# A change to a kernel

A Trainium2 kernel in raw Bass. Each change is traced through the code before it is run; then its result is given, and at the end why.

## The inputs

From the reference program:

~~~python
D_MODEL = 1024
BATCH = 1
SEQ = 1024
DEPTH = 1
DEC_BATCH = 8
DEC_SEQ = 4
PAST_LEN = 4096
PAGE_SIZE = 128
HEAD_DIM = 64
ATT_HEADS = 8
ATT_KV_HEADS = 2
ATT_REP = ATT_HEADS // ATT_KV_HEADS
CMP_BLOCK = 32
CMP_STRIDE = 16
CMP_HIDDEN = 64
SEL_BLOCK = 64
SEL_TOPN = 16
WINDOW = 512
SEL_Q_BLOCK = 64
WIN_Q_BLOCK = 128
N_BUCKETS = 32
MAX_DISTANCE = 128
SSD_HEADS = 8
SSD_HEAD_DIM = 64
SSD_GROUPS = 2
SSD_REP = SSD_HEADS // SSD_GROUPS
SSD_STATE = 64
SSD_CONV = 4
SSD_CHUNK = 128
D_ATT = ATT_HEADS * HEAD_DIM
D_SSD = SSD_HEADS * SSD_HEAD_DIM
D_MIX = D_ATT + D_SSD
D_KV = ATT_KV_HEADS * HEAD_DIM
D_CONV = D_SSD + 2 * SSD_GROUPS * SSD_STATE
D_FF = ((8 * D_MODEL // 3 + 255) // 256) * 256
OFF_KV = D_ATT
OFF_GATE = OFF_KV + 6 * D_KV
OFF_Z = OFF_GATE + 3 * ATT_HEADS
OFF_XBC = OFF_Z + D_SSD
OFF_DT = OFF_XBC + D_CONV
D_IN = OFF_DT + SSD_HEADS
RMS_EPS = 1e-6
SEL_FORCE = 1e30
kernel_name = 'hymba_nsa_ssd_step'
~~~

The reference program's inputs, by name, type and shape:

~~~text
x_prompt: float32 [1, 1024, 1024]
x_sample: float32 [8, 4, 1024]
cache_k_cmp: float32 [1, 320, 128, 2, 64]
cache_v_cmp: float32 [1, 320, 128, 2, 64]
cache_k_sel: float32 [1, 320, 128, 2, 64]
cache_v_sel: float32 [1, 320, 128, 2, 64]
cache_k_win: float32 [1, 8, 512, 2, 64]
cache_v_win: float32 [1, 8, 512, 2, 64]
state_conv: float32 [1, 8, 3, 768]
state_ssm: float32 [1, 8, 8, 64, 64]
page_table: int32 [8, 32]
norm_mix: float32 [1, 1024]
w_in: float32 [1, 1024, 2592]
q_norm: float32 [1, 64]
k_norm: float32 [1, 64]
cmp_pe: float32 [1, 2, 32, 64]
cmp_w1: float32 [1, 2, 32, 64, 64]
cmp_w2: float32 [1, 2, 64, 64]
rel_bias: float32 [32, 8]
conv_w: float32 [1, 4, 768]
conv_b: float32 [1, 768]
dt_bias: float32 [1, 8]
a_log: float32 [1, 8]
d_skip: float32 [1, 8]
ssd_norm: float32 [1, 512]
w_out: float32 [1, 1024, 1024]
norm_ffn: float32 [1, 1024]
w_gate: float32 [1, 1024, 2816]
w_up: float32 [1, 1024, 2816]
w_down: float32 [1, 2816, 1024]
~~~

## The kernel

This version passes the check below. Parts that the changes do not touch are left out, as marked.

~~~python
import math
from collections import deque, namedtuple
from contextlib import ExitStack, contextmanager
import numpy as np
import concourse.bass as bass
from concourse import mybir
from concourse.alu_op_type import AluOpType as ALU
ACT = mybir.ActivationFunctionType
AX = mybir.AxisListType
F32 = mybir.dt.float32
U32 = mybir.dt.uint32
I32 = mybir.dt.int32
P = 128
DM, SEQ, DB, DS, PAST, PAGE = 1024, 1024, 8, 4, 4096, 128
HD, NH, NG, REP = 64, 8, 2, 4
CSTRIDE, CHID, SELB, TOPN, WIN = 16, 64, 64, 15, 512
NBUCK, MAXDIST = 32, 128
DKV = NG * HD
DATT, DSSD, DCONV = NH * HD, 512, 768
# ... lines 20 to 27 left out
NT = SEQ // P
NS = DB * DS
KT = DM // P
TOK = SEQ + NS
PER = 4
B4 = 4
BIASW = 384
F32R = mybir.dt.float32r
HI, LO = 0, 1
# ... lines 37 to 60 left out
    at, out = 0, []
# ... lines 62 to 65 left out
    return np.concatenate(out, axis=1)
# ... lines 67 to 90 left out
def stage(nc, names):
    with ExitStack() as ctx:
        found = {}
        nums = []
        for name in names.split():
            count = 1
            if "*" in name:
                name, count = name.split("*")
            sems = [ctx.enter_context(nc.semaphore(f"{name}_{i}")) for i in range(int(count))]
            nums += [x.num for x in sems]
            found[name] = sems[0] if count == 1 else sems
        yield named(**found)
        with nc.Block() as block:
            @block.sync
            def _(sp):
                nums.sort()
                first = 0
                for i in range(1, len(nums) + 1):
                    if i == len(nums) or nums[i] != nums[i - 1] + 1:
                        sp.sem_clear(range(nums[first], nums[i - 1] + 1))
                        first = i
class Chain:
    def __init__(self, engine, sem):
        self.engine, self.sem, self.n = engine, sem, 0
    def __call__(self, instruction):
        self.n += 1
        instruction.then_inc(self.sem, 1)
        self.engine.wait_ge(self.sem, self.n)
        return instruction
Q_RAW, Q_UNITS = 2, 4
# ... lines 121 to 124 left out
W_RING, X_RING, EV_RING, RAW_RING = 3, 3, 3, 3
# ... lines 126 to 142 left out
        at = (g * REP + 2 * rp) * BCOPIES * BIASW + 127 - p0
        sp.dma_start(m.table[p0:p0 + BCOPIES, k % 2, :, SEQ - 256:SEQ],
                     bass.AP(m.negbias_dram.tensor, at, [[BIASW - 1, BCOPIES], [BCOPIES * BIASW, 2], [1, 256]])).then_inc(sem, 16)
def stage_project(nc, io, m):
    c = m.c
    n = NT + 1
    rows = [P] * NT + [NS]
    blocks = column_blocks()
    kind = [x[0] for x in blocks]
# ... lines 152 to 174 left out
    raw = a("w_in_raw", [P, RAW_RING, 4, P])
# ... lines 176 to 192 left out
    z_ = Region(nc, m.z_start, m.z_end)
    m.relx = z_("relx", [NBUCK + 1, NH])
    m.onehot = z_("onehot", [NBUCK + 1, BIASW])
    m.biasrow = z_("biasrow", [NH, BIASW])
    m.biasneg = z_("biasrow_negated", [NH, BIASW])
# ... lines 198 to 203 stand in the diff
    N_CMP = SEQ // CSTRIDE
    pe_rows = z_("cmp_pe_rows", [2 * CSTRIDE, 2, P])
    pe_T = z_("cmp_pe_T", [P, 2, 2 * CSTRIDE])
    w2 = z_("cmp_w2_early", [CHID, 2, HD])
    up = z_("second_half", [CHID, 2, NG, N_CMP + 2])
    hid = z_("hidden", [CHID, 2, NG, N_CMP])
# ... lines 210 to 241 left out
    with stage(nc, "x_loaded*3 raw_landed*3 first_landed*3 w_first w_hi w_ready x_root x_scaled x_turned u_whole u_hi u_ready projected taken_a "
# ... lines 243 to 266 left out
        def load_parameters(sp):
            for dst, src, sem in (
                    (m.alog[:, :], bass.AP(io.a_log.tensor, 0, [[0, P], [1, 8]]), m.params_in),
                    (m.gffn[:, :], io.norm_ffn.rearrange("o (c p) -> p (o c)", p=P), m.params_in),
# ... lines 271 to 280 stand in the diff
                def load_x(j):
# ... lines 282 to 601 left out
                def roots(i):
                    x_ = norms.index(i)
                    act.wait_ge(s.summed, x_ + 1)
                    if x_ >= 2:
                        taken(act, norms[x_ - 2])
                    nc.scalar.activation(rs[:, x_ % 2, :], SUMS[:, 0:PIECE], ACT.Sqrt, scale=1.0 / HD, bias=c("eps")).then_inc(s.rooted, 1)
# ... lines 608 to 724 left out
            def _(dve):
# ... lines 726 to 909 left out
                nc.vector.tensor_copy(raws[:, :, :, 0:3], SIDE[:, 0:6 * 24].rearrange("p (c b t) -> p c b t", c=6, b=DB)
# ... lines 911 to 917 stand in the diff
                    if i == last_item[6] + 1:
                        for h, (lo, hi) in enumerate(((0, 4), (4, 6))):
# ... lines 920 to 949 left out
    sb = Region(nc, m.work_end, m.mix_start)
# ... lines 951 to 953 left out
def by_head_pair(ap):
# ... lines 955 to 961 stand in the diff
    xe = sb("x_to_end", [P, 2, DSSD])
    xes = sb("x_to_end_s", [NS, DSSD])
# ... lines 964 to 966 left out
# ... lines 967 to 973 stand in the diff
# ... lines 974 to 978 left out
# ... lines 979 to 985 stand in the diff
    rows = [NS] + [P] * NT
    cols = [slice(SEQ, TOK)] + [slice(j * P, (j + 1) * P) for j in range(NT)]
    tile = [NT] + list(range(NT))
# ... lines 989 to 995 left out
# ... lines 996 to 1006 stand in the diff
            def _(pe):
# ... lines 1008 to 1094 left out
                def turn_out(b):
# ... lines 1096 to 1099 left out
                    if b >= 1:
                        pe.wait_ge(s.out_taken, b)
                    for i in range(2):
                        src = s0[:, b, i * P:(i + 1) * P] if b < DB else states[:, NT, i * P:(i + 1) * P]
# ... lines 1104 to 1110 stand in the diff
                        front(i)
# ... lines 1112 to 1118 left out
            def _(act):
                chain = Chain(act, s.act_c)
                def exps(i):
# ... lines 1122 to 1124 left out
                    for h in range(2):
                        act.wait_ge(s.seg_ready, 2 * i + h + 1)
                        nc.scalar.activation(seg[0:r, i % 2, 4 * h:4 * h + 4, 0:r],
                                             m.bank[SEG0 + h][0:r, 0:4 * r].rearrange("p (h l) -> p h l", h=4),
                                             ACT.Exp).then_inc(s.e_ready, 1)
                def square(i):
                    act.wait_ge(s.gated, i + 1)
                    for g in range(NG):
# ... lines 1133 to 1142 stand in the diff
                                         ACT.Copy).then_inc(s.out_taken, 1)
                act.wait_ge(s.sums_taken, 1)
                nc.scalar.activation(ex[:, :, :, :], sums[:, :, :, :], ACT.Exp)
# ... lines 1146 to 1148 left out
                for i in range(n + 1):
                    if i < n:
                        exps(i)
                    if i >= 3:
# ... lines 1153 to 1163 stand in the diff
                def steps(i):
# ... lines 1165 to 1189 left out
                for i in range(n + 1):
                    if i < n:
                        to_end(i)
                    if i + 2 < n:
# ... lines 1194 to 1199 stand in the diff
                def prologue():
                    nc.vector.tensor_tensor(strict_s[:, :], c("s_ones")[0:NS, 0:NS], tri(0), ALU.subtract)
# ... lines 1202 to 1266 left out
                def back(i):
                    r, j = rows[i], i - 1
                    if i >= 1:
# ... lines 1270 to 1282 left out
                        x.then_inc(s.sb_added, 1)
                    dve.wait_ge(s.yo_ready, i + 1)
                    nc.vector.tensor_tensor(by_head(out(i)), by_head(m.bank[YO][0:r, :]), per_head(decay(i, AC), r),
                                            ALU.mult).then_inc(s.yo_taken, 1)
# ... lines 1287 to 1297 stand in the diff
                        front(i)
                    if i == 0:
# ... lines 1300 to 1312 stand in the diff
                    for j in range(2):
                        src = io.cmp_w1[0, kv, 16 * j:16 * (j + 1), :, :].rearrange("(q s) d h -> (s d) q h", s=2)
                        sp.dma_start(w.w1[:, kv, :, j, :], src).then_inc(s.cmp_loaded, 16)
                for b in range(0, DB, 2):
# ... lines 1317 to 1327 stand in the diff
def stage_prompt_attention(nc, io, m):
    c = m.c
    assert SEQ // SELB <= 16
    sb = Region(nc, m.prompt_att_start, m.work_end)
# ... lines 1332 to 1337 left out
    U = NT * NG * 2
    negmax = sb("neg_max", [P, U, 2, 3])
    sums = sb("row_sums", [P, U, 2, 3])
    scale = sb("row_scale", [P, U, 2, 3])
    qd, units = m.qd, UNITS
    CMP, SEL, WINB = 0, 1, 2
# ... lines 1344 to 1386 left out
    with stage(nc, "gates_out gates_in tables q_loaded*2 q_split zeroed table_in*2 scored prepared exp_done rated scaled turned copied_v copied_a weighted o_taken dve_c pool_c") as s:
        def copied(engine, F):
            engine.wait_ge(s.copied_a if by_act[F] else s.copied_v, copies_before[F])
        with nc.Block() as block:
            @block.sync
            def _(sp):
# ... lines 1393 to 1405 left out
                for u in range(Q_RAW, U):
# ... lines 1407 to 1415 left out
                    if u == 14:
# ... lines 1417 to 1423 stand in the diff
                sp.wait_ge(s.gates_in, 16 * DB * NG)
# ... lines 1425 to 1497 left out
            def _(act):
                def exps(u, i):
                    t, g, rp = units[u]
                    n, branch, r = 4 * u + i, i // 2, i % 2
                    act.wait_ge(s.prepared, n + 1)
                    br, ring = (SEL, psel) if branch == 0 else (WINB, pwc)
                    p = ring[:, u % RING_P, r, 0:keys_of(t, branch)]
                    x = nc.scalar.activation(p, p, ACT.Exp, scale=-1.0, bias=negmax[:, u, r, br:br + 1],
                                             accum_out=sums[:, u, r, br:br + 1])
                    if branch == 1:
                        p = pwc[:, u % RING_P, r, CC:CC + cmp_keys(t)]
                        x = nc.scalar.activation(p, p, ACT.Exp, scale=-1.0, bias=negmax[:, u, r, CMP:CMP + 1],
                                                 accum_out=sums[:, u, r, CMP:CMP + 1])
                    x.then_inc(s.exp_done, 1)
                for u in range(U + BEHIND):
                    for i in range(4):
                        if u >= BEHIND:
                            for f in share(u - BEHIND, i):
                                if by_act[first_fill[u - BEHIND] + f]:
                                    copy(act, u - BEHIND, f)
                        if u < U:
                            exps(u, i)
# ... lines 1520 to 1553 left out
            def _(dve):
# ... lines 1555 to 1612 left out
                        ended = ends_at[u, i]
# ... lines 1614 to 1620 stand in the diff
    comp = lambda u, qs=range(8): [("comp", u, q) for q in qs]
    keys = lambda hb, js=range(8): [("keys", hb, j, b) for j in js for b in range(B4)]
# ... lines 1623 to 1632 left out
def sample_chunks():
    comp = lambda us: [("comp", u, sh, h) for u in us for sh in range(2) for h in range(2)]
# ... lines 1635 to 1665 stand in the diff
    at = {fill: f for f, fill in enumerate(order)}
    chunk_at = {chunk: n for n, chunk in enumerate(chunks)}
    LAST = {at["comp", u, 7]: u for u in range(16)}
# ... lines 1669 to 1675 stand in the diff
            return order[f][3] % 2 == 1 or (order[f][2] >= 4 and order[f][3] == 2)
        if kind == "comp":
            return order[f][2] % 2 == 1 or order[f][2] == 4
# ... lines 1679 to 1685 stand in the diff
        def copied(engine, f):
            engine.wait_ge(s.copied_a if ACT_FILLS[f] else s.copied_v, copies_before[f])
        def used(engine, *fill):
# ... lines 1689 to 1697 stand in the diff
                vs = io.s_v_sel.rearrange("o b t g d -> t (o b) (g d)")
# ... lines 1699 to 1705 left out
                def store(hb):
                    sp.wait_ge(s.o_ready, hb + 1)
                    for b in range(B4):
                        t0 = (hb * B4 + b) * DS
                        dst = io.o_dram[t0:t0 + DS, :].rearrange("t (g r d) -> t g r d", g=NG, r=REP)
# ... lines 1711 to 1716 stand in the diff
                                     ).then_inc(s.w2_in, 16)
                sp.dma_start(w.wk[:, :, :], window(io.cache_k_win, 0)).then_inc(s.win_k_in, 16)
                load_values(0)
                sp.wait_ge(s.turned, at["win", 0, 3] + 1)
                sp.dma_start(w.wk[:, :, :], window(io.cache_k_win, 1)).then_inc(s.win_k_in, 16)
                used(sp, "weights", 0, 9)
                load_values(1)
# ... lines 1724 to 1732 stand in the diff
                            pool.wait_ge(s.grouped, 4 * hb + 2 * h + sh + 1)
                        elif kind == "keys":
# ... lines 1735 to 1751 stand in the diff
# ... lines 1752 to 1756 left out
                    if kind == "comp":
                        u, q = hb, i
                        G = 2 * u + q // 4
# ... lines 1760 to 1786 left out
                def compress(f, u, q):
                    copied(pe, f)
                    if q == 0:
# ... lines 1790 to 1793 left out
                        elif u >= 2:
                            pe.wait_ge(s.added, 2 * u - 2)
                    mm = nc.tensor.matmul(m.bank[u % 2][:, :], m.cmp.w1[:, u % 2, q, :, :].rearrange("p j h -> p (j h)"),
                                          w.fill[:, f % SLOTS, :], start=(q == 0), stop=(q == 7))
# ... lines 1798 to 1803 stand in the diff
# ... lines 1804 to 1807 left out
                    mm.then_inc(s.projected, 1)
# ... lines 1809 to 1814 stand in the diff
                        mm = nc.tensor.matmul(m.bank[6][32 * b:32 * b + 32, 0:255], w.q[:, hb, b, :],
                                              w.kcT[:, b * 256:b * 256 + 255], start=True, stop=True)
                    mm.then_inc(s.used, 2)
# ... lines 1818 to 1914 left out
            def _(act):
# ... lines 1916 to 1922 left out
                def hidden(u):
                    act.wait_ge(s.added, 2 * u + 2)
                    if u >= 1:
# ... lines 1926 to 1931 stand in the diff
                        act.wait_ge(s.c_scored, hb)
                    nc.scalar.activation(w.kcT[:, :], w.kraw[:, hb, :], ACT.Square).then_inc(s.squared, 1)
# ... lines 1934 to 1937 left out
                def compressed_exp(hb):
# ... lines 1939 to 1941 left out
                    nc.scalar.activation(w.pc[:, 0:255], m.bank[6][:, 0:255], ACT.Exp, bias=w.nm[:, hb, 0:1],
# ... lines 1943 to 1948 stand in the diff
                                         ACT.Copy).then_inc(s.raw_taken, 1)
# ... lines 1950 to 1953 left out
                def scores_exp(hb, e):
                    act.wait_ge(s.s_ready, hb + 1)
# ... lines 1956 to 1964 stand in the diff
# ... lines 1965 to 1981 left out
            def _(dve):
                chain = Chain(dve, s.dve_c)
                def group(G, h):
                    u, sh = divmod(G, 2)
                    chunk = ("comp", u, sh, h)
                    chunk_here(dve, chunk)
                    if G >= 2:
                        dve.wait_ge(s.turned, at["comp", (G - 2) // 2, 4 * (G % 2) + 3] + 1)
                    nc.vector.tensor_copy(w.xr[:, G % 2, h, :].rearrange("p (g s d) -> p g s d", g=NG, s=8),
                                          ring(chunk).rearrange("p (s g d) -> p g s d", g=NG, s=8)
                                          ).then_inc(s.grouped, 1)
                def add(u):
                    dve.wait_ge(s.shifted, 2 * u + 2)
                    nc.vector.tensor_tensor(w.up[0:CHID, 0:255], w.up[0:CHID, 1:256], m.bank[u % 2][0:CHID, 0:255],
                                            ALU.add).then_inc(s.added, 1)
                    nc.vector.tensor_tensor(w.up[CHID:P, 0:255], w.up[CHID:P, 0:255], m.bank[u % 2][CHID:P, 257:512],
                                            ALU.add).then_inc(s.added, 1)
# ... lines 1999 to 2025 left out
                def compressed_weights(hb):
# ... lines 2027 to 2029 left out
# ... lines 2030 to 2035 stand in the diff
# ... lines 2036 to 2052 left out
                def first_max():
# ... lines 2054 to 2059 stand in the diff
                    i = nc.vector.tensor_tensor(
# ... lines 2061 to 2102 left out
                for f in range(n_fills + 2):
# ... lines 2104 to 2107 left out
                    if f + 3 in first_of and first_of[f + 3] >= 2:
                        group(first_of[f + 3], 1)
                    if f - 2 in LAST:
                        add(LAST[f - 2])
                    if f - 6 in LAST:
                        take(LAST[f - 6])
                    for hb in range(2):
                        since = f - END[hb]
# ... lines 2116 to 2141 left out
                            row_scales(hb)
# ... lines 2143 to 2153 stand in the diff
    w.vn = sb("new_v", [DS, B4, 2, DKV])
# ... lines 2155 to 2161 stand in the diff
    w.pc = sb("p_cmp_s", [P, 256])
    w.imp = sb("importance", [P, 257])
    w.score = sb("score", [P, SCORES])
    w.left = sb("not_selected", [P, SCORES])
    w.top = sb("top", [P, 16])
    w.mask = sb("block_mask", [P, 64])
# ... lines 2168 to 2183 stand in the diff
    place_token_sums(nc, m, m.base_end, m.base_end + 14 * size, m.base_end + 17 * size, m.mix_start)
# ... lines 2185 to 2188 left out
    raw = nc.alloc_sbuf_tensor_at("w_out_raw", [P, KT, DM], F32, offset=m.base_end)
    wo = low("w_out", [P, 2, KT, DM], F32R)
# ... lines 2191 to 2196 left out
    rows = [P] * NT + [NS]
    four = lambda bank, r: bank[:, :].rearrange("p (k q) -> p k q", k=4)[:, :, 0:r]
    mixed_T = lambda j, h: four(m.bank[6 + h] if j == NT or h == 1 else m.mix[:, j, 0:DATT], rows[j])
    with stage(nc, "o_loaded x_loaded*3 w_loaded*8 w_hi w_split turned mT_hi mT_ready mixed h_ready h_stored h_normed "
                   "h_turned u_whole u_sum u_hi u_split h_root h_rstd act_c h_early") as s:
        with nc.Block() as block:
# ... lines 2203 to 2228 left out
            def _(act):
# ... lines 2230 to 2238 left out
                def statistics(j):
# ... lines 2240 to 2242 left out
                    nc.scalar.activation(ss[0:r, 2 + j % 2:3 + j % 2], ss[0:r, 0:1], ACT.Sqrt, scale=1.0 / DM,
                                         bias=c("eps")[0:r, :]).then_inc(s.h_root, 1)
# ... lines 2245 to 2251 stand in the diff
                    if j >= 1:
# ... lines 2253 to 2299 left out
            def _(dve):
                def mix_lo(j):
                    for h in range(2):
                        dve.wait_ge(s.mT_hi, 2 * j + h + 1)
                        nc.vector.tensor_tensor(mT[:, j % 2, LO, 4 * h:4 * h + 4, 0:rows[j]], mixed_T(j, h),
                                                mT[:, j % 2, HI, 4 * h:4 * h + 4, 0:rows[j]].bitcast(F32),
                                                ALU.subtract).then_inc(s.mT_ready, 1)
# ... lines 2307 to 2314 stand in the diff
                    if j >= 1:
# ... lines 2316 to 2353 left out
QUARTER = TOK // 4
# ... lines 2355 to 2373 left out
        for part in (HI, LO):
# ... lines 2375 to 2378 left out
    for k, (i, part) in enumerate(rest):
# ... lines 2380 to 2396 left out
    raw = [m.gate_raw, up_raw]
# ... lines 2398 to 2519 left out
            def _(pe):
                def turn(t):
                    for side in range(2):
                        for tg in range(2):
                            for p, i in enumerate(PRODUCTS):
                                if tg == 0:
                                    pe.wait_ge(s.w_split, t * 14 + 7 * side + p + 1)
                                elif side == 0:
                                    pe.wait_ge(s.u_split, p + 1)
                                pe.wait_ge(s.c_done, t * 32 + 16 * side + 8 * tg + needs[tg][i])
                                for k in range(kh):
                                    for a, b in TERMS:
                                        mm = nc.tensor.matmul(bank(tg, i), wp[side, p][:, a, k, :], m.u[tg, i, b][:, k, :],
                                                              start=(k == 0 and (a, b) == TERMS[0]),
                                                              stop=(k == kh - 1 and (a, b) == TERMS[-1]))
                                mm.then_inc(s.m_done, 1)
                with pe.Fori(0, last) as t:
                    turn(t)
                turn(last)
# ... lines 2539 to 2634 left out
def stage_ffn_down(nc, io, m):
    NC, GR, RG, RR = 512, 2, 4, G_RING
    NGR = FT // GR
    N = 2 * NGR
    sb = Region(nc, m.w_down_at, m.end)
# ... lines 2640 to 2678 left out
            def _(pool):
                for f in range(W_EARLY, FT):
                    nc.gpsimd.dma_start(m.w_down_whole[f][:, :], wd[:, f, :]).then_inc(m.w_landed[f], 16)
# ... lines 2682 to 2722 left out
            def _(act):
                def body(t, n, groups):
                    for q, (g, x) in enumerate(groups):
                        i = tile(t, n, x)
                        if n == 0 and (g, 0) == (g, x):
                            for f in range(g * GR, (g + 1) * GR):
                                act.wait_ge(m.w_landed[f], 16)
                                if f == 13:
                                    act.wait_ge(m.g_stored[1], 16 * (FT // 2))
                                nc.scalar.activation(whi[:, f, :], m.w_down_whole[f][:, :], ACT.Copy).then_inc(s.w_hi, 1)
                        landed(act, t, n, q)
                        free(act, s.used, t, n, q, RG)
                        nc.scalar.activation(gp[:, q % RG, HI, :, 0:i.rows], gr[:, q % RR, :, 0:i.rows],
                                             ACT.Copy).then_inc(s.g_hi, 1)
                rounds(act, body)
                x = tile(None, trips + 1, 0)
                act.wait_ge(s.used, N * (trips + 1) + NGR)
                for h in range(2):
                    nc.scalar.activation(sample_low[0:NS, h * NC:(h + 1) * NC], m.bank[x.banks[h]][NS:2 * NS, :],
                                         ACT.Copy).then_inc(s.sample_low, 1)
# ... lines 2743 to 2806 left out
class Region:
    def __init__(self, nc, start, end):
        self.nc, self.at, self.end = nc, start, end
    def __call__(self, name, shape, dtype=F32):
        size = int(np.prod(shape[1:])) * (2 if dtype == mybir.dt.bfloat16 else 4)
        t = self.nc.alloc_sbuf_tensor_at(name, list(shape), dtype, offset=self.at)
        self.at += -(-size // 32) * 32
        assert self.at <= self.end, (name, self.at, self.end)
        return t
class Memory:
    def __init__(self, nc):
# ... lines 2818 to 2821 left out
        sb = Region(nc, start, end)
# ... lines 2823 to 2827 left out
# ... lines 2828 to 2834 stand in the diff
# ... lines 2835 to 2838 left out
# ... lines 2839 to 2844 stand in the diff
        self.kcd = sb("kc_parts", [P, NG, SEQ // CSTRIDE], F32R)
        self.vc = sb("vc", [SEQ // CSTRIDE, DKV])
        self.sample_end = sb.at
# ... lines 2848 to 2852 left out
        self.qT_start = sb.at
# ... lines 2854 to 2861 left out
# ... lines 2862 to 2868 stand in the diff
        return self.consts[:, a:b]
def program(nc, io):
# ... lines 2871 to 2879 stand in the diff
# ... lines 2880 to 2914 left out
~~~

## The check

Each version is built for the chip and then run in the instruction-level simulator with its race detector on. The run must end, and the outputs must be finite and agree with the reference within bounds. A version can fail by a data race, a semaphore race, a deadlock, NaN or inf, wrong values, a read of memory that it has not written, or a refusal by the build. The simulator fills memory that was never written with NaN and refuses most reads of bytes that still belong to an earlier tile.

## Change 1, to the kernel above

~~~diff
--- before.py
+++ after.py
@@ -198,6 +198,7 @@
     m.pages = z_("pages", [16, 2 * DB], I32)
     m.pagef = z_("pagef", [16, 2 * DB])
     m.rowf = z_("rowf", [P, 2 * DB])
+    halff = z_("half_rows_f", [P, 2, 2 * DB])
     gain_rows = z_("gain_rows", [KT + 2, P])
     warm = z_("warm", [P, 1])
     junk = z_("junk", [P, DM], mybir.dt.bfloat16)
@@ -271,10 +272,11 @@
                     (m.convb[:, :], io.conv_b.rearrange("o (c p) -> p (o c)", p=P), m.params_in),
                     (m.dtb[:, :], bass.AP(io.dt_bias.tensor, 0, [[0, P], [1, 8]]), m.params_in),
                     (m.dskip[:, :], bass.AP(io.d_skip.tensor, 0, [[0, P], [1, 8]]), m.params_in),
+                    (m.ssdg[:, :], io.ssd_norm.rearrange("o (k p) -> p (o k)", p=P), m.params_in),
                     (m.kn[:, :], bass.AP(io.k_norm.tensor, 0, [[0, P], [1, HD]]), m.params_in),
                     *[(m.convw[:, k, :], io.conv_w[0, k, :].rearrange("(c p) -> p c", p=P), m.params_in) for k in range(4)]):
                 sp.dma_start(dst, src, allow_slow_non_contiguous=True).then_inc(sem, 16)
-        N_PARAMS = 10
+        N_PARAMS = 11
         with nc.Block() as block:
             @block.sync
             def _(sp):
@@ -911,7 +913,9 @@
                                       ).then_inc(s.state_taken, 1)
                 nc.vector.tensor_copy(pe_T[:, :, :], SIDE[:, 320:384].rearrange("p (k t) -> p k t", k=2))
                 chain(nc.vector.tensor_scalar(m.rowf[:, :], SIDE[:, 256:256 + 2 * DB], 8.0, c("p_mod"), ALU.mult, ALU.add))
-                nc.vector.tensor_copy(m.rows[:, :], m.rowf[:, :]).then_inc(s.page_row, 1)
+                nc.vector.tensor_scalar(halff[:, 0, :], m.rowf[:, :], 2.0, None, ALU.mult)
+                chain(nc.vector.tensor_scalar(halff[:, 1, :], m.rowf[:, :], 2.0, 1.0, ALU.mult, ALU.add))
+                nc.vector.tensor_copy(m.half_rows[:, :, :], halff[:, :, :]).then_inc(s.page_row, 1)
                 for i, (b, p) in enumerate(items):
                     if kind[b] == CONV and p == 2:
                         taps(b)
@@ -955,7 +959,8 @@
     return ap.rearrange("o b (i h) p n -> (h p) (o b) i n", h=2)
 def stage_ssd(nc, io, m):
     c = m.c
-    sb = Region(nc, m.qT_start, m.work_end)
+    sb = Region(nc, m.qT_start, m.work_end - (RING - EARLY) * HW_ * 4)
+    hout = sb("state_out", [P, DB + 1, 2, NG, HD])
     td = sb("dt_steps", [P, 2, 8, P])
     seg = sb("seg", [P, 2, 8, P])
     xdt = sb("xdt", [P, 2, DSSD])
@@ -967,7 +972,6 @@
     bm = sb("b_of_b", [NS, DB, P])
     states = sb("states", [P, NT + 1, 256])
     s0 = sb("state0", [P, DB, 256])
-    hout = sb("state_out", [P, DB + 1, 2, NG, HD])
     diag = sb("dskip_diag", [P, 4, P])
     db = sb("dta_of_b", [NS, DB, 8])
     sums = sb("dta_sums", [P, 3, NT, 8])
@@ -979,7 +983,7 @@
     dec = sb("decay_of_chunk", [P, NT, 4])
     dec_b = sb("decay_of_b", [P, DB, 4])
     n = NT + 1
-    ysum = sb("y_squares", [P, 3, n, NG])
+    ysum = m.ysum
     junk = sb("junk_y", [P, 256])
     AC, TOT, DIFF = 0, 1, 2
     XT, SIDE, SEG0, TURN, Y, YO, ST = 0, 1, 2, 4, 5, 6, 7
@@ -996,11 +1000,11 @@
     strict_s = sb("strict_s", [NS, NS])
     strict = lambda i: strict_s[:, :] if i == 0 else strict_p[:, :]
     hd = by_head_pair
-    BATCH = 5
+    chunks = sample_chunks()
     w = place_compression(nc, m)
     with stage(nc, "cmp_loaded padded zeroed db_ready sums_ready sums_taken ex_ready s0_turned s0_taken cm_ready cpad_ready diag_ready bm_ready "
                    "td_ready xt_ready seg_ready e_ready side_ready bt_ready m_ready xdt_ready xe_ready st_ready state_ready "
-                   "yo_ready yo_taken y_ready y_taken gated squared rstd_ready sb_ready sb_added turned_out out_taken stored "
+                   "yo_ready yo_taken y_ready y_taken gated squared sb_ready sb_added turned_out out_taken "
                    "act_c dve_c") as s:
         with nc.Block() as block:
             @block.tensor
@@ -1104,7 +1108,7 @@
                         x = nc.tensor.transpose(m.bank[TURN][:, i * P:(i + 1) * P], src, c("ident"))
                     x.then_inc(s.turned_out, 1)
                 sums_of_dta()
-                pe.wait_ge(m.ssm_loaded, 80)
+                pe.wait_ge(m.ssm_loaded, 64)
                 turn_states()
                 for i in range(n + 1):
                     if i < n:
@@ -1133,10 +1137,6 @@
                         x = nc.scalar.activation(junk[0:rows[i], :], out(i)[:, 256 * g:256 * (g + 1)], ACT.Square,
                                                  accum_out=ysum[0:rows[i], 0, i, g:g + 1])
                         chain(x)
-                def roots(a, b):
-                    chain(nc.scalar.activation(ysum[:, 1, a:b, :], ysum[:, 0, a:b, :], ACT.Ln, scale=1.0 / 256,
-                                               bias=c("eps")))
-                    nc.scalar.activation(ysum[:, 2, a:b, :], ysum[:, 1, a:b, :], ACT.Exp, scale=-0.5).then_inc(s.rstd_ready, 1)
                 def take_out(b):
                     act.wait_ge(s.turned_out, b + 1)
                     nc.scalar.activation(hout[:, b, :, :, :].rearrange("p i g n -> p (i g n)"), m.bank[TURN][:, 0:256],
@@ -1153,11 +1153,8 @@
                         take_out(i - 3)
                     if i >= 2:
                         square(i - 2)
-                        if i - 2 == BATCH - 1:
-                            roots(0, BATCH)
                 take_out(DB - 1)
                 square(n - 1)
-                roots(BATCH, n)
                 take_out(DB)
             @block.gpsimd
             def _(pool):
@@ -1194,6 +1191,8 @@
                         steps(i + 2)
                     if i >= 1:
                         gate(i - 1)
+                    if i < EARLY:
+                        gather(nc, io, m, i, chunks[i])
             @block.vector
             def _(dve):
                 chain = Chain(dve, s.dve_c)
@@ -1287,11 +1286,6 @@
                     dve.wait_ge(s.y_ready, i + 1)
                     dve.wait_ge(s.yo_taken, i + 1)
                     nc.vector.tensor_tensor(out(i), out(i), m.bank[Y][0:r, :], ALU.add).then_inc(s.y_taken, 1)
-                def finish(i):
-                    for g in range(NG):
-                        part = out(i)[:, 256 * g:256 * (g + 1)]
-                        nc.vector.scalar_tensor_tensor(part, part, ysum[0:rows[i], 2, i, g:g + 1],
-                                                       m.ssdn[0:rows[i], 256 * g:256 * (g + 1)], ALU.mult, ALU.mult)
                 prologue()
                 for i in range(n + 1):
                     if i < n:
@@ -1300,13 +1294,6 @@
                         decays()
                     if i >= 1:
                         back(i - 1)
-                    if i == n:
-                        dve.wait_ge(s.rstd_ready, 1)
-                        for k in range(BATCH):
-                            finish(k)
-                dve.wait_ge(s.rstd_ready, 2)
-                for k in range(BATCH, n):
-                    finish(k)
             @block.sync
             def _(sp):
                 for kv in range(2):
@@ -1317,11 +1304,10 @@
                     sp.wait_ge(s.out_taken, b + 2)
                     for i in range(4):
                         sp.dma_start(hd(io.s_ssm)[:, b:b + 2, i, :], hout[:, b:b + 2, i % 2, i // 2, :]
-                                     ).then_inc(s.stored, 16)
+                                     ).then_inc(m.ssd_stored, 16)
                 sp.wait_ge(s.out_taken, DB + 1)
                 for i in range(4):
-                    sp.dma_start(hd(io.p_ssm)[:, 0, i, :], hout[:, DB, i % 2, i // 2, :]).then_inc(s.stored, 16)
-                sp.wait_ge(s.stored, 16 * (4 * DB // 2 + 4))
+                    sp.dma_start(hd(io.p_ssm)[:, 0, i, :], hout[:, DB, i % 2, i // 2, :]).then_inc(m.ssd_stored, 16)
                 sp.wait_ge(s.cmp_loaded, 16 * 4)
 SUBS = PAGE // CSTRIDE
 CW = CSTRIDE * DKV
@@ -1417,7 +1403,6 @@
                         for i in range(4):
                             sp.dma_start(m.hin[:, :, i % 2, i // 2, :], by_head_pair(io.state_ssm)[:, :, i, :]
                                          ).then_inc(m.ssm_loaded, 16)
-                        sp.dma_start(m.ssdn, bass.AP(io.ssd_norm.tensor, 0, [[0, P], [1, DSSD]])).then_inc(m.ssm_loaded, 16)
                 for p0 in range(0, P, 16):
                     sample_bias_tables(p0)
                 sp.wait_ge(s.tables, 16 * 32)
@@ -1614,7 +1599,8 @@
                 for v in ended:
                     take_o(v)
 SCORES = PAST // SELB + 1
-RING = 12
+RING, EARLY = 12, 9
+SSD_STORES = 16 * (4 * DB // 2 + 4)
 SLOTS = 8
 HW_ = CSTRIDE * DKV // 2
 def sample_order():
@@ -1635,31 +1621,18 @@
     four = lambda kind, hb: [(kind, hb, h, sh, b) for h in range(2) for sh in range(2) for b in range(B4)]
     return (comp(range(11)) + four("keys", 0) + comp(range(11, 16)) + four("values", 0) + four("keys", 1) +
             four("values", 1))
-def prepare_sample_attention(nc, io, m, w):
-    with stage(nc, "zeroed dve_c") as s:
-        with nc.Block() as block:
-            @block.gpsimd
-            def _(pool):
-                nc.gpsimd.memset(w.w2[:, :, :], 0.0)
-                nc.gpsimd.memset(w.q[:, :, :, :], 0.0).then_inc(s.zeroed, 1)
-            @block.vector
-            def _(dve):
-                chain = Chain(dve, s.dve_c)
-                chain(nc.vector.tensor_copy(w.rowf[:, 0, :], m.rows[:, :]))
-                nc.vector.memset(w.hid[:, :], 0.0)
-                chain(nc.vector.tensor_scalar(w.rowf[:, 1, :], w.rowf[:, 0, :], 2.0, 1.0, ALU.mult, ALU.add))
-                nc.vector.memset(w.pc[:, :], 0.0)
-                chain(nc.vector.tensor_scalar(w.rowf[:, 0, :], w.rowf[:, 0, :], 2.0, None, ALU.mult))
-                nc.vector.memset(w.imp[:, :], 0.0)
-                nc.vector.memset(w.score[:, SCORES - 1:SCORES], 2e30)
-                nc.vector.tensor_copy(w.rows[:, :, :], w.rowf[:, :, :])
-                dve.wait_ge(s.zeroed, 1)
-                for g in range(NG):
-                    rows = slice(64 * g, 64 * g + 64)
-                    for b in range(DB):
-                        nc.vector.tensor_copy(
-                            w.q[rows, b // B4, b % B4, g * 16:g * 16 + 16].rearrange("p (t r) -> p r t", t=DS),
-                            m.qTs[rows, :, b * DS:(b + 1) * DS])
+def ring_slot(m, n):
+    return m.ring[:, (n + RING - EARLY) % RING, :]
+def gather(nc, io, m, n, chunk):
+    if chunk[0] == "comp":
+        _, u, sh, h = chunk
+        b, cache = u // 2, (io.cache_k_cmp, io.cache_v_cmp)[u % 2]
+    else:
+        kind, hb, h, sh, b = chunk
+        b, cache = hb * B4 + b, io.cache_k_sel if kind == "keys" else io.cache_v_sel
+    nc.gpsimd.indirect_dma_start(
+        ring_slot(m, n), None, cache.rearrange("o n (a s) g d -> (o n a) (s g d)", s=CSTRIDE // 2),
+        bass.IndirectOffsetOnAxis(ap=m.half_rows[:, sh, 2 * b + h:2 * b + h + 1], axis=0)).then_inc(m.ring_landed[n % RING], 16)
 def sample_attention(nc, io, m, w):
     c = m.c
     order, chunks = sample_order(), sample_chunks()
@@ -1669,7 +1642,8 @@
     END = [at["comp", 8 * hb + 7, 7] for hb in range(2)]
     first_of = {at["comp", u, 4 * sh]: 2 * u + sh for u in range(16) for sh in range(2)}
     n_fills = len(order)
-    caches = (io.cache_k_cmp, io.cache_v_cmp)
+    ysum = m.ysum
+    scales = [(j, g) for j in range(NT + 1) for g in range(NG)]
     def by_act(f):
         kind = order[f][0]
         if kind == "keys":
@@ -1679,7 +1653,7 @@
         return f % 2 == 1
     ACT_FILLS = [by_act(f) for f in range(n_fills)]
     copies_before = [sum(1 for x in ACT_FILLS[:f + 1] if x == ACT_FILLS[f]) for f in range(n_fills)]
-    with stage(nc, "turned copied_v copied_a used grouped w2_in win_k_in win_v_in shifted added hidden_done projected "
+    with stage(nc, "zeroed q_placed turned copied_v copied_a used grouped w2_in win_k_in win_v_in shifted added hidden_done projected "
                    "taken squared k_sums k_rstd k_normed c_scored c_ready c_exp c_weights imp_done masked "
                    "raw_taken s_taken s_ready s_exp w_taken w_ready w_exp "
                    "o_ready stored dve_c act_c") as s:
@@ -1689,9 +1663,9 @@
             engine.wait_ge(s.used, at[fill] + 1)
         def chunk_here(engine, chunk):
             n = chunk_at[chunk]
-            engine.wait_ge(w.landed[n % RING], 16 * (n // RING + 1))
+            engine.wait_ge(m.ring_landed[n % RING], 16 * (n // RING + 1))
         def ring(chunk):
-            return w.ring[:, chunk_at[chunk] % RING, :]
+            return ring_slot(m, chunk_at[chunk])
         with nc.Block() as block:
             @block.sync
             def _(sp):
@@ -1711,6 +1685,7 @@
                         for g in range(NG):
                             sp.dma_start(dst[:, g, :, :], w.os[b * 32 + g * 16:b * 32 + g * 16 + 16, hb, g * HD:(g + 1) * HD]
                                          ).then_inc(s.stored, 16)
+                sp.wait_ge(s.zeroed, 1)
                 for kv in range(2):
                     for g in range(NG):
                         sp.dma_start(w.w2[64 * g:64 * g + 64, kv, g * HD:(g + 1) * HD], io.cmp_w2[0, kv, :, :]
@@ -1724,9 +1699,27 @@
                 store(0)
                 store(1)
                 sp.wait_ge(s.stored, 16 * 16)
+                sp.wait_ge(m.ssd_stored, SSD_STORES)
             @block.gpsimd
             def _(pool):
-                for n, chunk in enumerate(chunks):
+                def place_queries():
+                    for g in range(NG):
+                        rows = slice(64 * g, 64 * g + 64)
+                        for b in range(DB):
+                            x = nc.gpsimd.tensor_copy(
+                                w.q[rows, b // B4, b % B4, g * 16:g * 16 + 16].rearrange("p (t r) -> p r t", t=DS),
+                                m.qTs[rows, :, b * DS:(b + 1) * DS])
+                    x.then_inc(s.q_placed, 1)
+                nc.gpsimd.memset(w.w2[:, :, :], 0.0)
+                nc.gpsimd.memset(w.hid[:, 255:256], 0.0)
+                nc.gpsimd.memset(w.pc[:, 255:256], 0.0)
+                nc.gpsimd.memset(w.imp[:, 0:257:256], 0.0)
+                nc.gpsimd.memset(w.score[:, SCORES - 1:SCORES], 2e30)
+                nc.gpsimd.memset(w.q[:, :, :, :], 0.0).then_inc(s.zeroed, 1)
+                for n, chunk in list(enumerate(chunks))[EARLY:]:
+                    if n == RING:
+                        pool.wait_ge(s.zeroed, 1)
+                        place_queries()
                     if n >= RING:
                         kind, hb, h, sh = chunks[n - RING][:4]
                         if kind == "comp":
@@ -1735,17 +1728,7 @@
                             pool.wait_ge(s.turned, at["keys", hb, 4 * h + 2 * sh + 1, chunks[n - RING][4]] + 1)
                         else:
                             used(pool, "weights", hb, 4 * h + 2 * sh + 1)
-                    if chunk[0] == "comp":
-                        _, u, sh, h = chunk
-                        b, cache = u // 2, caches[u % 2]
-                    else:
-                        kind, hb, h, sh, b = chunk
-                        b, cache = hb * B4 + b, io.cache_k_sel if kind == "keys" else io.cache_v_sel
-                    nc.gpsimd.indirect_dma_start(
-                        w.ring[:, n % RING, :], None,
-                        cache.rearrange("o n (a s) g d -> (o n a) (s g d)", s=CSTRIDE // 2),
-                        bass.IndirectOffsetOnAxis(ap=w.rows[:, sh, 2 * b + h:2 * b + h + 1], axis=0)
-                    ).then_inc(w.landed[n % RING], 16)
+                    gather(nc, io, m, n, chunk)
             @block.tensor
             def _(pe):
                 def turn(f):
@@ -1798,6 +1781,7 @@
                     mm.then_inc(s.used, 1)
                 def project(u):
                     if u == 0:
+                        pe.wait_ge(s.zeroed, 1)
                         pe.wait_ge(s.w2_in, 16 * 4)
                     pe.wait_ge(s.hidden_done, u + 1)
                     if u >= 1:
@@ -1809,6 +1793,7 @@
                 def score_compressed(f, hb):
                     copied(pe, f - 1)
                     copied(pe, f)
+                    pe.wait_ge(s.q_placed, 1)
                     if hb:
                         pe.wait_ge(s.o_ready, 1)
                     for b in range(B4):
@@ -1926,6 +1911,13 @@
                         act.wait_ge(s.projected, u)
                     nc.scalar.activation(w.hid[:, 0:255], w.up[:, 0:255], ACT.Silu,
                                          bias=m.cmp_pre[:, u % 2:u % 2 + 1]).then_inc(s.hidden_done, 1)
+                def ssd_roots():
+                    chain(nc.scalar.activation(ysum[:, 1, :, :], ysum[:, 0, :, :], ACT.Ln, scale=1.0 / 256, bias=c("eps")))
+                    chain(nc.scalar.activation(ysum[:, 2, :, :], ysum[:, 1, :, :], ACT.Exp, scale=-0.5))
+                def ssd_scale(j, g):
+                    r, tile = (NS, NT) if j == 0 else (P, j - 1)
+                    part = m.mix[0:r, tile, DATT + 256 * g:DATT + 256 * (g + 1)]
+                    nc.scalar.activation(part, part, ACT.Copy, scale=ysum[0:r, 2, j, g:g + 1])
                 def squares(hb):
                     act.wait_ge(s.taken, 8 * hb + 7)
                     if hb:
@@ -1943,6 +1935,8 @@
                                          accum_out=w.sum[:, hb, 0:1]).then_inc(s.c_exp, 1)
                 def raw_scores(hb, j):
                     used(act, "keys", hb, j, 3)
+                    if hb == 0 and j == 0:
+                        act.wait_ge(m.ssd_stored, SSD_STORES)
                     if hb:
                         weights_turned(act, 7)
                     nc.scalar.activation(w.ss[:, DS + j * 512:DS + (j + 1) * 512], m.bank[(j + 1) % 2][:, :],
@@ -1956,9 +1950,12 @@
                     part = w.ss[:, (DS + 1024 * e if e else 0):DS + 1024 * (e + 1)]
                     nc.scalar.activation(part, part, ACT.Exp, bias=w.nm[:, hb, 2:3],
                                          accum_out=w.sum[:, hb, 2 + e:3 + e]).then_inc(s.s_exp, 1)
+                ssd_roots()
                 for f in range(n_fills):
                     if ACT_FILLS[f]:
                         copy(act, f)
+                        if f >= 16 and scales:
+                            ssd_scale(*scales.pop(0))
                     if f - 2 in LAST:
                         shift(LAST[f - 2])
                     if f - 3 in LAST:
@@ -2030,6 +2027,7 @@
                     chain(nc.vector.reciprocal(rs, rs))
                     nc.vector.tensor_scalar(w.pc[:, 0:255], w.pc[:, 0:255], rs, None, ALU.mult).then_inc(s.c_weights, 1)
                 def block_scores(hb):
+                    dve.wait_ge(s.zeroed, 1)
                     dve.wait_ge(s.imp_done, hb + 1)
                     chain(nc.vector.tensor_copy(w.imp[:, 1:256], m.bank[6][:, 0:255]))
                     chain(nc.vector.tensor_reduce(w.score[:, 0:64], w.imp[:, 1:257].rearrange("p (j x) -> p j x", x=4),
@@ -2054,6 +2052,8 @@
                     chain(nc.vector.tensor_reduce(w.pm[:, 0:1], w.ss[:, DS:DS + 2048], AX.X, ALU.max))
                 def take_scores(hb, j):
                     used(dve, "keys", hb, j, 3)
+                    if hb == 0 and j == 4:
+                        dve.wait_ge(m.ssd_stored, SSD_STORES)
                     if hb:
                         weights_turned(dve, 7)
                     v = w.ss[:, DS + j * 512:DS + (j + 1) * 512]
@@ -2143,11 +2143,11 @@
                         if f == at["weights", hb, 9] + 2:
                             combine(hb)
 def stage_sample_attention(nc, io, m):
-    sb = Region(nc, m.sample_end, m.work_end)
+    sb = Region(nc, m.sample_end, m.work_end - RING * HW_ * 4)
     w = Buffers()
-    w.ring = sb("cache_ring", [P, RING, HW_])
     w.xr = sb("rows_grouped", [P, 2, 2, HW_])
     w.fill = sb("turned", [P, SLOTS, 512])
+    w.kraw = sb("kc_s", [P, 2, 1024])
     w.ss = sb("scores_s", [P, PAST + DS])
     w.wk = sb("win_k", [P, B4, 4 * DKV])
     w.wv = sb("win_v", [P, B4, 4 * DKV])
@@ -2155,7 +2155,6 @@
     w.w2 = sb("cmp_w2_both", [P, 2, NG * HD])
     w.up = sb("second_half_s", [P, 256])
     w.hid = sb("hidden_s", [P, 256])
-    w.kraw = sb("kc_s", [P, 2, 1024])
     w.kcT = sb("kcT_s", [P, 1024])
     w.vc = sb("vc_s", [P, 2, B4, 2, DKV])
     w.kst = sb("kc_stats_s", [P, 48])
@@ -2168,16 +2167,11 @@
     w.sw = sb("p_win_s", [P, WIN + DS])
     w.os = sb("out_s", [P, 2, P])
     w.q = sb("q_by_sequence", [P, 2, B4, 32])
-    w.rowf = sb("half_rows_f", [P, 2, 2 * DB])
-    w.rows = sb("half_rows", [P, 2, 2 * DB], U32)
     w.nm = sb("neg_max_s", [P, 2, 3])
     w.pm = sb("part_max_s", [P, 6])
     w.sum = sb("row_sums_s", [P, 2, 7])
     w.rs = sb("row_scale_s", [P, 2, 3])
-    prepare_sample_attention(nc, io, m, w)
-    with ExitStack() as ctx:
-        w.landed = [ctx.enter_context(nc.semaphore(f"ring_landed_{i}")) for i in range(RING)]
-        sample_attention(nc, io, m, w)
+    sample_attention(nc, io, m, w)
 def stage_finish_mixer(nc, io, m):
     c = m.c
     size = KT // 2 * QUARTER * 4
@@ -2245,7 +2239,8 @@
                 mix_hi(0)
                 for k in range(KT):
                     act.wait_ge(s.w_loaded[k], 16)
-                    nc.scalar.activation(wo[:, HI, k, :], raw[:, k, :], ACT.Copy).then_inc(s.w_hi, 1)
+                    gain = m.ssdg[:, k - 4:k - 3] if k >= 4 else 1.0
+                    nc.scalar.activation(wo[:, HI, k, :], raw[:, k, :], ACT.Copy, scale=gain).then_inc(s.w_hi, 1)
                 for j in range(n + 1):
                     if j + 1 < n:
                         mix_hi(j + 1)
@@ -2307,8 +2302,12 @@
                 mix_lo(0)
                 for k in range(KT):
                     dve.wait_ge(s.w_hi, k + 1)
-                    nc.vector.tensor_tensor(wo[:, LO, k, :], raw[:, k, :], wo[:, HI, k, :].bitcast(F32),
-                                            ALU.subtract).then_inc(s.w_split, 1)
+                    if k < 4:
+                        x_ = nc.vector.tensor_tensor(wo[:, LO, k, :], raw[:, k, :], wo[:, HI, k, :].bitcast(F32), ALU.subtract)
+                    else:
+                        x_ = nc.vector.scalar_tensor_tensor(wo[:, LO, k, :], raw[:, k, :], m.ssdg[:, k - 4:k - 3],
+                                                            wo[:, HI, k, :].bitcast(F32), ALU.mult, ALU.subtract)
+                    x_.then_inc(s.w_split, 1)
                 for j in range(n + 1):
                     if j + 1 < n:
                         mix_lo(j + 1)
@@ -2828,7 +2827,7 @@
         self.dtb = sb("dtb", [P, 8])
         self.alog = sb("alog", [P, 8])
         self.dskip = sb("dskip", [P, 8])
-        self.rows = sb("rows", [P, 2 * DB], U32)
+        self.ssdg = sb("ssd_gain", [P, DSSD // P])
         self.srow = sb("srow", [P, 132])
         self.gates = sb("gates", [P, NT + 1, 3 * NH])
         self.gate_rows = sb("gate_rows", [P, 2, 3])
@@ -2839,6 +2838,8 @@
         self.qTs = sb("qTs", [P, REP, NS])
         self.ksTs = sb("ksTs", [P, NS])
         self.kwTs = sb("kwTs", [P, NS])
+        self.half_rows = sb("half_rows", [P, 2, 2 * DB], U32)
+        self.ysum = sb("y_squares", [P, 3, NT + 1, NG])
         self.dt_start = sb.at
         self.dt = sb("dt", [P, NT + 1, 16])
         self.cmp_pre = sb("cmp_pe_sum", [P, 2])
@@ -2862,7 +2863,7 @@
         self.mix_start = end - (NT + 1) * DM * 4
         self.work_end = self.mix_start - 8960
         self.mix = nc.alloc_sbuf_tensor_at("mix", [P, NT + 1, DM], F32, offset=self.mix_start)
-        self.ssdn = self.mix[:, NT, 0:DSSD]
+        self.ring = nc.alloc_sbuf_tensor_at("cache_ring", [P, RING, HW_], F32, offset=self.work_end - RING * HW_ * 4)
         self.hin = self.mix[:, 0:DB, DATT:DATT + 4 * HD].rearrange("p b (i g d) -> p b i g d", i=2, g=NG)
     def c(self, name):
         a, b = CONST_COLS[name]
@@ -2871,9 +2872,11 @@
     m = Memory(nc)
     with (nc.semaphore("bias_in") as m.bias_in,
           nc.semaphore("params_in") as m.params_in, nc.semaphore("gate_in") as m.gate_in,
-          nc.semaphore("q_first") as m.q_first, nc.semaphore("ssm_loaded") as m.ssm_loaded):
+          nc.semaphore("q_first") as m.q_first, nc.semaphore("ssm_loaded") as m.ssm_loaded,
+          nc.semaphore("ssd_stored") as m.ssd_stored):
         with ExitStack() as ctx:
             several = lambda name, n: [ctx.enter_context(nc.semaphore(f"{name}_{i}")) for i in range(n)]
+            m.ring_landed = several("ring_landed", RING)
             m.g_stored, m.g_landed, m.w_landed = several("g_stored", 2), several("g_landed", G_RING), several("w_landed", FT)
             for f in STAGES:
                 f(nc, io, m)
~~~

### Trace

1. The hunks in order.
- Project: adds scratch `halff` [P,2,16]; loads `m.ssdg`; `N_PARAMS` 10 to 11; `m.half_rows` replaces `m.rows`.
- SSD: region end becomes `m.work_end - (RING - EARLY) * HW_ * 4`; `hout` moves first; `ysum` becomes `m.ysum`; `roots`, `finish` and `rstd_ready` go; `ssm_loaded` 80 to 64; Pool issues nine gathers; stores count on `m.ssd_stored`, with no wait in this stage.
- Prompt attention: the load of `m.ssdn` goes.
- Sample: `prepare_sample_attention` goes; Pool does the zeroing and query placement; `zeroed` and `q_placed` are added; ACT does the SSD roots and scales; `kraw` moves ahead of `ss`; the ring and its 12 semaphores move to `m`.
- Finish: the SSD gain goes into HI and LO of `w_out`.
- Memory: `rows` and `ssdn` go; `ssdg`, `half_rows`, `ysum`, `ring` and `ssd_stored` are added.

2. Row indices. `rowf` is chained. `halff[:, 0]` is 2·rowf. The chained `halff[:, 1]` is 2·rowf+1, and its wait follows both writes in Vector order. The copy to U32 then gives the two half rows. The old code gave the same pair from the integer rows. The values stay exact if they are below 2^24. `page_row` is still incremented once. Its waiter is left out.

3. Parameter count. One DMA is added and `N_PARAMS` rises by one. `o (k p) -> p (o k)` on 512 gains gives [128,4], the shape of `ssdg`.

4. Ring slots. `ring_slot` is `(n + 3) % 12`. Chunk 0 is slot 3, chunk 8 is slot 11, chunks 9 to 11 are slots 0 to 2, and chunk 12 is slot 3 again. The semaphore is `n % 12` with target `16 * (n // 12 + 1)`: 16 for chunk 0, 32 for chunk 12. Slot and semaphore pair one to one. Chunk 12 waits for chunk 0's consumer, because the test on `chunks[n - RING]` remains. No two DMAs in flight share one of these semaphores.

5. Ring bytes against the SSD stage. One slot is 1024·4 = 4096 bytes and the ring is 49152. Slot 3 begins at `work_end - 36864`. The SSD limit is only `work_end - 12288`. Do SSD tensors reach the 24576 bytes that the assertion leaves open? The limit allocates nothing, so only the sum matters. Visible: `hout` 9216, `td` 8192, `seg` 8192, `xdt` 4096, `xe` 4096, `xes` 2048, `bm` 4096, `states` 9216, `s0` 8192, `diag` 2048, `db` 256, `sums` 768, `dec` 128, `dec_b` 128, `junk` 1024 and `strict_s` 128, in all 61824. Eight lines of further tensors, `strict_p` and the value of `qT_start` are left out.

6. An estimate of the window. The sample tensors total about 100 KB from `sample_end`, and the ring adds 49152 up to `work_end`, so that distance is at least about 149 KB. If `hout` is meant to lie under `ss`, then `qT_start` is 40960 to about 48100 above `sample_end`. That leaves at least 101 to 108 KB for SSD, or 65 to 72 KB below slot 3, plus any slack. The visible 61.8 KB fits and the hidden tensors decide. The guard is too weak to prove separation, and an overlap is not shown either. This stays the main risk.

7. Other early gather hazards. The indices were written in an earlier stage. The compression weights lie in `Region(nc, m.work_end, m.mix_start)`, above the ring. The sample region ends at `work_end - 49152`, below every slot, so its tensors cannot touch a landing gather.

8. `hout` after its stage. The stores number 4·4 + 4 = 20, and 20·16 = 320 equals `SSD_STORES`. In sample attention `xr`, `fill` and `kraw` take 16384 + 16384 + 8192 = 40960 bytes, then `ss` takes 16400. ACT waits for 320 before `raw_scores(0, 0)` and Vector before `take_scores(0, 4)`. These cover `ss` if they are the first on each engine. The schedule and the offset of `qT_start` are left out. Moving `kraw` ahead of `ss` fits this design. Sync also waits at the end.

9. Zeroing. Are the smaller memsets enough? `hid` is written at 0:255 by ACT and column 255 by Pool. `pc` is the same. `imp` gets columns 0 and 256 from the step of 256, and 1:256 from Vector. `w2` is zeroed before its loads by `sp.wait_ge(s.zeroed, 1)`. Tensor waits for `zeroed` in `project(0)`, and Vector in `block_scores`. `q_placed` precedes `score_compressed`. Pool waits on `zeroed` before copying over `q`, which covers the other-core hazard that the Trainium skill's GPSIMD page describes. All operands are SBUF, so they are legal for Pool.

10. Does placement deadlock? Pool issues chunks 9 to 11 without waiting, then places queries at n = 12, before waiting for any consumer. Tensor's first need for `q_placed` comes after unit 7, so no cycle arises. The window-score matmuls are left out.

11. SSD normalisation. Squares end in the SSD stage. `ssd_roots` chains Ln then Exp, giving (mean + eps)^(-1/2). It reads all 128 partitions of entry 0, though `square(0)` writes 32. The old `roots` read the same span, and the write that fills the rest is left out. `m.ysum` lies below `sample_end`, so it survives. There are 18 scales, one per ACT fill from fill 16. Comp fills alone supply far more than 18. Each scales 256 columns once: (0,0) is tile 8, rows 0:32; (8,1) is tile 7, the last half. `ssd_scale` reads `ysum` after the chained roots.

12. Gain fold. `w_out` row block k ≥ 4 meets mix columns from 512, and gain column k−4 holds channels 128(k−4)+p. HI is the rounded raw·gain and LO is raw·gain − HI, so HI + LO gives the folded weight. The [P,1] scale and scalar are per partition, the form that the Trainium skill's ScalarE and VectorE pages describe.

13. Removed loads. `ssm_loaded` now gets four DMAs, 64, and Tensor waits for 64. No printed line still reads `ssdn`, `w.rows` or `rstd_ready`.

14. Weighing. The counts, indices, memsets and algebra close. The riskiest new access is the early gather into slots 3 to 11 beside live SSD tensors. The region assertion covers only the last three slots, and the printed sizes stay below slot 3 on the estimate. A data race there is the leading alternative. No failure follows from a printed line, so the forecast is a narrow pass.

Verdict before the run: it passes the check (chance of passing: 56 in 100).

### Result

The version failed with a data race.

~~~text
RaceCondition: Serialization hazard (Pool instruction with Q7 core 4 reading SBUF partitions 64-79 then Pool instruction with Q7 core 0 reading SBUF partitions 64-79): the earlier instruction completes at semaphore $115 >= 16 and engine Pool has only waited for $115 >= 0 when the current instruction issues; two Q7 cores both reading, or both writing, the same 16 SBUF partitions at the same time can corrupt data and hang the Pool engine (seen on trn2 hardware). Make the Pool engine wait for the earlier instruction's completion before it issues the current one.
Earlier instruction:
I-9371 :  PL DMACopy out=[dt.float32@cache_ring_77_set:[[12288, 128], [1, 1024]]] in=[dt.float32@in_cache_k_cmp_set:[[1024, 5120], [1, 1024]], dt.uint32@half_rows_64_set+3:[[32, 128], [1, 1]], R[Pool_last_index_9369]] queue=qPoolDynamic mode=Copy oob_is_err=True cce_op=AluOpType.bypass single_packet=False ant_dge_precooked=False  update:S[ring_landed_9]+=16
Current instruction:
I-9387 :  PL TensorCopy out=[dt.float32@q_by_sequence_9318_set+16400:[[256, 64], [1, 4], [4, 4]]] in=[dt.float32@qTs_61_set+8192:[[128, 64], [32, 4], [1, 4]]] 
~~~

## Trying a fix

The message pairs the gather that updates `ring_landed_9` with a Pool TensorCopy. Offset `half_rows+3` is chunk 9: u = 2, sh = 0, h = 1, so `2 * b + h` = 3. In it core 4 reads partitions 64-79. The copy writes `w.q` from `m.qTs` with `rows` 64 to 127; its cores count from partition 64, so core 0 reads 64-79. Chunks 9 to 11 are issued without a Pool wait before `place_queries()`, and `s.zeroed` covers only the memsets. The change put these copies on Pool. The same clash stands behind them: the gather of chunk 12 follows the last copies with no wait on `q_placed`. A repair must part both sides. Placing the queries on Vector does it at once, without making Pool wait for its gathers.

~~~diff
--- before.py
+++ after.py
@@ -1703,12 +1703,4 @@
             @block.gpsimd
             def _(pool):
-                def place_queries():
-                    for g in range(NG):
-                        rows = slice(64 * g, 64 * g + 64)
-                        for b in range(DB):
-                            x = nc.gpsimd.tensor_copy(
-                                w.q[rows, b // B4, b % B4, g * 16:g * 16 + 16].rearrange("p (t r) -> p r t", t=DS),
-                                m.qTs[rows, :, b * DS:(b + 1) * DS])
-                    x.then_inc(s.q_placed, 1)
                 nc.gpsimd.memset(w.w2[:, :, :], 0.0)
                 nc.gpsimd.memset(w.hid[:, 255:256], 0.0)
@@ -1718,7 +1710,4 @@
                 nc.gpsimd.memset(w.q[:, :, :, :], 0.0).then_inc(s.zeroed, 1)
                 for n, chunk in list(enumerate(chunks))[EARLY:]:
-                    if n == RING:
-                        pool.wait_ge(s.zeroed, 1)
-                        place_queries()
                     if n >= RING:
                         kind, hb, h, sh = chunks[n - RING][:4]
@@ -1979,4 +1968,12 @@
             def _(dve):
                 chain = Chain(dve, s.dve_c)
+                dve.wait_ge(s.zeroed, 1)
+                for g in range(NG):
+                    rows = slice(64 * g, 64 * g + 64)
+                    for b in range(DB):
+                        x = nc.vector.tensor_copy(
+                            w.q[rows, b // B4, b % B4, g * 16:g * 16 + 16].rearrange("p (t r) -> p r t", t=DS),
+                            m.qTs[rows, :, b * DS:(b + 1) * DS])
+                x.then_inc(s.q_placed, 1)
                 def group(G, h):
                     u, sh = divmod(G, 2)
~~~

After the patch the sample stage's printed Pool compute is memsets from partition 0, where each core keeps its own partitions. Vector waits for `zeroed` before writing `w.q`, and Tensor's `q_placed` wait is still met by one increment. Pool reaches the memsets without waiting for Vector, so no cycle arises, and no space is added. The larger risk is a second fault hidden so far: bytes of `hout` under a sample tensor, or a left-out reader without a wait. Chance of passing: 73 in 100.

The patched version passed the check.

The pass confirms that the Pool copies were at fault and that no second fault showed behind them; the patched version was not run on a chip. It cures the fault. It gives up query placement on Pool: Vector now waits for `zeroed` and makes 16 copies before its first `group`. Another place is Pool itself, with waits for the gathers' completions before the copies and for `q_placed` before chunk 12.

## Why change 1 failed

The deciding rule comes from the message: two Q7 cores that both read, or both write, the same 16 partitions need a completion wait between their instructions, even where neither changes what the other reads. The Trainium skill's GPSIMD page states the related fact that consecutive Pool instructions are no barrier between cores. Before the change these copies ran on Vector, in the separate stage of `prepare_sample_attention`. The hazard is real on trn2, so a chip could corrupt data or hang.

The trace in hindsight. Step 9 went wrong: "Pool waits on `zeroed` before copying over `q`, which covers the other-core hazard". It checked only the pair memset and copy, and left out the gathers' index reads from SBUF. Step 10 even set down the order, "Pool issues chunks 9 to 11 without waiting, then places queries", but tested it only for deadlock.

Step 14 made the ring overlap the leading data race. The sums of step 5 recount correctly: 61824 bytes visible, slot 3 at `work_end - 36864`, limit at `work_end - 12288`. The patched version keeps both the weak guard and the early gathers and passes the check, so the overlap was not this fault. The sentence "No failure follows from a printed line" was false: the gathers, the copies and the missing wait are all printed.

To carry over. When compute moves onto Pool beside indirect gathers, compare each operand's start partition with the operands of the Pool instructions before and after it, the gathers' index reads included. Where the core map shifts, so that two cores read, or write, the same 16 partitions, look for a Pool wait that covers the earlier instruction's completion. A wait for the memsets does not cover the gathers.
